# SSD decode state update reworked: token inputs spread across partitions by transposes, with the B factor applied in the vector engine's state add

A Trainium2 kernel in raw Bass, reviewed for correctness before it was run.

## The reference

~~~python
import math
import jax, jax.numpy as jnp
from jax import lax
import numpy as np
D_MODEL = 1024
BATCH = 1
SEQ = 256
DEPTH = 2
DEC_BATCH = 8
DEC_SEQ = 1
PAST_LEN = 2048
PAGE_SIZE = 128
N_AB_LAYERS = (DEPTH + 1) // 2
N_C_LAYERS = DEPTH // 2
CHUNK = 64
GLA_HEADS = 4
GLA_DK = D_MODEL // 2 // GLA_HEADS
GLA_DV = D_MODEL // GLA_HEADS
GLA_KEY = GLA_HEADS * GLA_DK
GLA_VAL = GLA_HEADS * GLA_DV
GLA_RANK = 16
GLA_NORMALIZER = 16.0
SSD_INNER = D_MODEL
SSD_HEADDIM = 64
SSD_HEADS = SSD_INNER // SSD_HEADDIM
SSD_STATE = 128
SSD_GROUPS = 2
SSD_CONV = 4
SSD_CONV_DIM = SSD_INNER + 2 * SSD_GROUPS * SSD_STATE
HG_EXPAND = 128
HG_HEADS = D_MODEL // HG_EXPAND
HG_F = HG_HEADS * HG_EXPAND
HG_I = D_MODEL
HG_DI = HG_I // HG_HEADS
N_EXPERTS = 16
N_GROUPS = 4
EXPERTS_PER_GROUP = N_EXPERTS // N_GROUPS
TOP_K = 2
D_FF_EXPERT = 512
ALPHA = (2 * DEPTH) ** 0.25
BETA = (8 * DEPTH) ** -0.25
EPS = 1e-5
AB_SPLITS = (GLA_KEY, GLA_KEY, GLA_VAL, GLA_VAL, GLA_RANK, SSD_INNER, SSD_CONV_DIM, SSD_HEADS)
AB_IN = sum(AB_SPLITS)
C_SPLITS = (HG_F, HG_F, HG_I, HG_I)
C_IN = sum(C_SPLITS)
kernel_name = 'hybrid_gla_ssd_hgrn2_moe_step'
F32 = jnp.float32
def split_cols(a, sizes):
    offs = np.cumsum(sizes)[:-1].tolist()
    return jnp.split(a, offs, axis=-1)
def heads(a, h):
    return a.reshape(a.shape[:-1] + (h, -1))
def layer_norm(x, w, b):
    xf = x.astype(F32)
    mu = xf.mean(-1, keepdims=True)
    var = jnp.square(xf - mu).mean(-1, keepdims=True)
    return ((xf - mu) * lax.rsqrt(var + EPS) * w + b).astype(x.dtype)
def rms_norm(x, w):
    xf = x.astype(F32)
    return (xf * lax.rsqrt(jnp.mean(xf * xf, -1, keepdims=True) + EPS) * w).astype(x.dtype)
def chunked_gated_linear(q, k, v, g, s0, scalar_decay, out_dtype):
    bsz, L = q.shape[0], q.shape[1]
    C = min(CHUNK, L)
    n = -(-L // C)
    pad = n * C - L
    def prep(a):
        a = jnp.pad(a.astype(F32), [(0, 0), (0, pad)] + [(0, 0)] * (a.ndim - 2))
        a = a.reshape((bsz, n, C) + a.shape[2:])
        return jnp.moveaxis(a, 1, 0)
    qc, kc, vc, gc = prep(q), prep(k), prep(v), prep(g)
    causal = jnp.tril(jnp.ones((C, C), bool))
    def step(S, inp):
        qb, kb, vb, gb = inp
        G = jnp.cumsum(gb, axis=1)
        G_last = G[:, -1]
        if scalar_decay:
            diff = G[:, :, None, :] - G[:, None, :, :]
            decay = jnp.exp(jnp.where(causal[None, :, :, None], diff, -jnp.inf))
            scores = jnp.einsum('bthk,bshk->btsh', qb, kb) * decay
            q_dec = qb * jnp.exp(G)[..., None]
            k_dec = kb * jnp.exp(G_last[:, None] - G)[..., None]
            s_dec = jnp.exp(G_last)[..., None, None]
        else:
            diff = G[:, :, None] - G[:, None, :]
            decay = jnp.exp(jnp.where(causal[None, :, :, None, None], diff, -jnp.inf))
            scores = jnp.einsum('bthk,bshk,btshk->btsh', qb, kb, decay)
            q_dec = qb * jnp.exp(G)
            k_dec = kb * jnp.exp(G_last[:, None] - G)
            s_dec = jnp.exp(G_last)[..., None]
        o = jnp.einsum('btsh,bshv->bthv', scores, vb) + jnp.einsum('bthk,bhkv->bthv', q_dec, S)
        S = S * s_dec + jnp.einsum('bshk,bshv->bhkv', k_dec, vb)
        return S, o
    S, o = lax.scan(step, s0.astype(F32), (qc, kc, vc, gc))
    o = jnp.moveaxis(o, 0, 1).reshape((bsz, n * C) + o.shape[3:])[:, :L]
    return o.astype(out_dtype), S.astype(s0.dtype)
def causal_conv(xbc, buf, w, b):
    L = xbc.shape[1]
    xp = jnp.concatenate([buf.astype(xbc.dtype), xbc], axis=1)
    out = b
    for j in range(SSD_CONV):
        out = out + xp[:, j:j + L] * w[j]
    return jax.nn.silu(out), xp[:, L:]
def ab_mixer(x, s_gla, s_ssd, s_conv, w_in, w_gk2, b_gk2, gla_norm_w, conv_w, conv_b,
             dt_bias, a_log, d_skip, ssd_norm_w, w_out):
    bsz, L, _ = x.shape
    q, k, v, g_out, lr, z, xbc, dt = split_cols(x @ w_in, AB_SPLITS)
    gk = jax.nn.log_sigmoid((lr @ w_gk2 + b_gk2).astype(F32)) / GLA_NORMALIZER
    o_gla, s_gla = chunked_gated_linear(heads(q, GLA_HEADS) * GLA_DK ** -0.5, heads(k, GLA_HEADS),
                                        heads(v, GLA_HEADS), heads(gk, GLA_HEADS), s_gla, False, x.dtype)
    o_gla = (rms_norm(o_gla, gla_norm_w) * jax.nn.silu(heads(g_out, GLA_HEADS))).reshape(bsz, L, GLA_VAL)
    xbc, s_conv = causal_conv(xbc, s_conv, conv_w, conv_b)
    xs, Bm, Cm = split_cols(xbc, (SSD_INNER, SSD_GROUPS * SSD_STATE, SSD_GROUPS * SSD_STATE))
    xs = heads(xs, SSD_HEADS)
    rep = SSD_HEADS // SSD_GROUPS
    Bm = jnp.repeat(heads(Bm, SSD_GROUPS), rep, axis=2)
    Cm = jnp.repeat(heads(Cm, SSD_GROUPS), rep, axis=2)
    dt = jax.nn.softplus(dt.astype(F32) + dt_bias.astype(F32))
    A = -jnp.exp(a_log.astype(F32))
    y, s_ssd = chunked_gated_linear(Cm, Bm * dt[..., None], xs, dt * A, s_ssd, True, x.dtype)
    y = y + d_skip[:, None].astype(y.dtype) * xs
    yz = y.reshape(bsz, L, SSD_INNER) * jax.nn.silu(z)
    yz = rms_norm(heads(yz, SSD_GROUPS), ssd_norm_w.reshape(SSD_GROUPS, -1)).reshape(bsz, L, SSD_INNER)
    out = jnp.concatenate([o_gla, yz], axis=-1) @ w_out
    return out, s_gla, s_ssd, s_conv
def hgrn_mixer(x, s_hg, w_in, lb, norm_w, w_out):
    bsz, L, _ = x.shape
    q, f, i, g = split_cols(x @ w_in, C_SPLITS)
    q = jax.nn.silu(q)
    lb = lb.astype(F32)
    forget = lb + (1.0 - lb) * jax.nn.sigmoid(f.astype(F32))
    o, s_hg = chunked_gated_linear(heads(q, HG_HEADS), heads(1.0 - forget, HG_HEADS), heads(i, HG_HEADS),
                                   heads(jnp.log(forget), HG_HEADS), s_hg, False, x.dtype)
    o = (rms_norm(o, norm_w) * jax.nn.silu(heads(g, HG_HEADS))).reshape(bsz, L, HG_I)
    return o @ w_out, s_hg
def moe(h, router_w, router_bias, w_gate, w_up, w_down):
    bsz, L, D = h.shape
    t = h.reshape(-1, D)
    scores = jax.nn.sigmoid((t @ router_w).astype(F32))
    sel = scores + router_bias.astype(F32)
    grp = lax.top_k(sel.reshape(-1, N_GROUPS, EXPERTS_PER_GROUP), TOP_K)[0].sum(-1)
    best = jnp.argmax(grp, axis=-1)
    in_group = (jnp.arange(N_EXPERTS) // EXPERTS_PER_GROUP)[None, :] == best[:, None]
    _, idx = lax.top_k(jnp.where(in_group, sel, -jnp.inf), TOP_K)
    w = jnp.take_along_axis(scores, idx, axis=-1)
    w = w / w.sum(-1, keepdims=True)
    gates = (jax.nn.one_hot(idx, N_EXPERTS, dtype=F32) * w[..., None]).sum(1)
    y = jnp.zeros(t.shape, F32)
    for e in range(N_EXPERTS):
        he = jax.nn.silu(t @ w_gate[e]) * (t @ w_up[e])
        y = y + gates[:, e:e + 1] * (he @ w_down[e])
    return y.astype(h.dtype).reshape(bsz, L, D)
def trunk(x, st_gla, st_ssd, st_conv, st_hg, p, lbs):
    new_gla, new_ssd, new_conv, new_hg = [], [], [], []
    for layer in range(DEPTH):
        j = layer // 2
        if layer % 2 == 0:
            mix, sg, ss, sc = ab_mixer(x, st_gla[j], st_ssd[j], st_conv[j], p['w_in_ab'][j], p['w_gk2'][j],
                                       p['b_gk2'][j], p['gla_norm_w'][j], p['conv_w'][j], p['conv_b'][j],
                                       p['dt_bias'][j], p['a_log'][j], p['d_skip'][j], p['ssd_norm_w'][j],
                                       p['w_out_ab'][j])
            new_gla.append(sg)
            new_ssd.append(ss)
            new_conv.append(sc)
        else:
            mix, sh = hgrn_mixer(x, st_hg[j], p['w_in_c'][j], lbs[layer], p['hg_norm_w'][j], p['w_out_c'][j])
            new_hg.append(sh)
        x = layer_norm(ALPHA * x + mix, p['ln1_w'][layer], p['ln1_b'][layer])
        ff = moe(x, p['router_w'], p['router_bias'], p['w_gate'][layer], p['w_up'][layer], p['w_down'][layer])
        x = layer_norm(ALPHA * x + ff, p['ln2_w'][layer], p['ln2_b'][layer])
    return x, jnp.stack(new_gla), jnp.stack(new_ssd), jnp.stack(new_conv), jnp.stack(new_hg)
def setup_inputs(seed: int = 0) -> dict:
    key = jax.random.key(seed)
    ks = iter(jax.random.split(key, 40))
    def nrm(shape, scale):
        return jax.random.normal(next(ks), shape, F32) * scale
    ab_off = np.cumsum((0,) + AB_SPLITS)
    ab_scale = np.ones(AB_IN, np.float32)
    ab_scale[ab_off[2]:ab_off[3]] = BETA
    ab_scale[ab_off[6]:ab_off[6] + SSD_INNER] = BETA
    c_off = np.cumsum((0,) + C_SPLITS)
    c_scale = np.ones(C_IN, np.float32)
    c_scale[c_off[2]:c_off[3]] = BETA
    dt0 = jnp.exp(jax.random.uniform(next(ks), (N_AB_LAYERS, SSD_HEADS), F32, math.log(1e-3), math.log(1e-1)))
    dt_bias = dt0 + jnp.log(-jnp.expm1(-dt0))
    a_log = jnp.log(jax.random.uniform(next(ks), (N_AB_LAYERS, SSD_HEADS), F32, 1.0, 16.0))
    return {
        'x_prompt': nrm((BATCH, SEQ, D_MODEL), 1.0),
        'x_sample': nrm((DEC_BATCH, DEC_SEQ, D_MODEL), 1.0),
        'state_gla': nrm((N_AB_LAYERS, DEC_BATCH, GLA_HEADS, GLA_DK, GLA_DV), 1.0),
        'state_ssd': nrm((N_AB_LAYERS, DEC_BATCH, SSD_HEADS, SSD_STATE, SSD_HEADDIM), 0.5),
        'state_conv': nrm((N_AB_LAYERS, DEC_BATCH, SSD_CONV - 1, SSD_CONV_DIM), 1.0),
        'state_hgrn': nrm((N_C_LAYERS, DEC_BATCH, HG_HEADS, HG_EXPAND, HG_DI), 1.0),
        'w_in_ab': nrm((N_AB_LAYERS, D_MODEL, AB_IN), D_MODEL ** -0.5) * jnp.asarray(ab_scale),
        'w_gk2': nrm((N_AB_LAYERS, GLA_RANK, GLA_KEY), GLA_RANK ** -0.5),
        'b_gk2': nrm((N_AB_LAYERS, GLA_KEY), 0.1),
        'gla_norm_w': 1.0 + nrm((N_AB_LAYERS, GLA_DV), 0.02),
        'conv_w': nrm((N_AB_LAYERS, SSD_CONV, SSD_CONV_DIM), SSD_CONV ** -0.5),
        'conv_b': nrm((N_AB_LAYERS, SSD_CONV_DIM), 0.02),
        'dt_bias': dt_bias,
        'a_log': a_log,
        'd_skip': 1.0 + nrm((N_AB_LAYERS, SSD_HEADS), 0.02),
        'ssd_norm_w': 1.0 + nrm((N_AB_LAYERS, SSD_INNER), 0.02),
        'w_out_ab': nrm((N_AB_LAYERS, GLA_VAL + SSD_INNER, D_MODEL), (GLA_VAL + SSD_INNER) ** -0.5 * BETA),
        'w_in_c': nrm((N_C_LAYERS, D_MODEL, C_IN), D_MODEL ** -0.5) * jnp.asarray(c_scale),
        'lower_bounds': nrm((DEPTH, HG_F), 0.1),
        'hg_norm_w': 1.0 + nrm((N_C_LAYERS, HG_DI), 0.02),
        'w_out_c': nrm((N_C_LAYERS, HG_I, D_MODEL), HG_I ** -0.5 * BETA),
        'router_w': nrm((D_MODEL, N_EXPERTS), D_MODEL ** -0.5),
        'router_bias': nrm((N_EXPERTS,), 0.01),
        'w_gate': nrm((DEPTH, N_EXPERTS, D_MODEL, D_FF_EXPERT), D_MODEL ** -0.5),
        'w_up': nrm((DEPTH, N_EXPERTS, D_MODEL, D_FF_EXPERT), D_MODEL ** -0.5),
        'w_down': nrm((DEPTH, N_EXPERTS, D_FF_EXPERT, D_MODEL), D_FF_EXPERT ** -0.5 * BETA),
        'ln1_w': 1.0 + nrm((DEPTH, D_MODEL), 0.02),
        'ln1_b': nrm((DEPTH, D_MODEL), 0.02),
        'ln2_w': 1.0 + nrm((DEPTH, D_MODEL), 0.02),
        'ln2_b': nrm((DEPTH, D_MODEL), 0.02),
    }
def reference(x_prompt, x_sample, state_gla, state_ssd, state_conv, state_hgrn,
              w_in_ab, w_gk2, b_gk2, gla_norm_w, conv_w, conv_b, dt_bias, a_log, d_skip, ssd_norm_w, w_out_ab,
              w_in_c, lower_bounds, hg_norm_w, w_out_c,
              router_w, router_bias, w_gate, w_up, w_down,
              ln1_w, ln1_b, ln2_w, ln2_b):
    p = dict(w_in_ab=w_in_ab, w_gk2=w_gk2, b_gk2=b_gk2, gla_norm_w=gla_norm_w, conv_w=conv_w, conv_b=conv_b,
             dt_bias=dt_bias, a_log=a_log, d_skip=d_skip, ssd_norm_w=ssd_norm_w, w_out_ab=w_out_ab,
             w_in_c=w_in_c, hg_norm_w=hg_norm_w, w_out_c=w_out_c, router_w=router_w, router_bias=router_bias,
             w_gate=w_gate, w_up=w_up, w_down=w_down, ln1_w=ln1_w, ln1_b=ln1_b, ln2_w=ln2_w, ln2_b=ln2_b)
    lbs = jax.nn.softmax(lower_bounds.astype(F32), axis=0)
    lbs = jnp.cumsum(lbs, axis=0) - lbs[0]
    bp = x_prompt.shape[0]
    def zeros_like_state(s):
        return jnp.zeros((s.shape[0], bp) + s.shape[2:], x_prompt.dtype)
    y_prompt, gla_p, ssd_p, conv_p, hg_p = trunk(x_prompt, zeros_like_state(state_gla), zeros_like_state(state_ssd),
                                                 zeros_like_state(state_conv), zeros_like_state(state_hgrn), p, lbs)
    y_sample, gla_s, ssd_s, conv_s, hg_s = trunk(x_sample, state_gla, state_ssd, state_conv, state_hgrn, p, lbs)
    return (y_prompt, y_sample, gla_p, ssd_p, conv_p, hg_p, gla_s, ssd_s, conv_s, hg_s)
_drawn_inputs = setup_inputs
def setup_inputs(seed=0):
    import zlib
    import numpy as np
    out = dict(_drawn_inputs(seed))
    spreads = {}
    factors = {'gla_norm_w': 3.294, 'ssd_norm_w': 3.456, 'hg_norm_w': 3.36}
    for name, (base, spread) in spreads.items():
        noise = np.random.default_rng([zlib.crc32(name.encode()), seed]).standard_normal(out[name].shape)
        drawn = base * np.exp(spread * noise) if base else spread * noise
        out[name] = __import__('jax').numpy.asarray(drawn.astype(out[name].dtype))
    for name, factor in factors.items():
        out[name] = (out[name] * factor).astype(out[name].dtype)
    return out
~~~

## The kernel before

This version passed the check below.

Parts that the change does not touch are left out, as marked.

~~~python
import itertools
from contextlib import ExitStack
import concourse.bass as bass
from concourse import mybir
F32 = mybir.dt.float32
ALU = mybir.AluOpType
ACT = mybir.ActivationFunctionType
AX = mybir.AxisListType.X
P = 128
D = 1024
DC = D // P
NP = 256
NB = 8
T = NP + NB
DEPTH = 2
ALPHA = (2 * DEPTH) ** 0.25
EPS = 1e-5
C = 64
NC = NP // C
CS = 128
NCS = NP // CS
E_N, E_G, E_K, FF = 16, 4, 2, 512
SLOTS = 6
SLOT_W = 4096
HEAD_SCALE = 128 ** -0.5
SSD_HEADS = 16
CAP = 64
PCAP = CAP - NB
PLIM = PCAP
DR = 64
NORM_GLA, NORM_SSD, NORM_HG = 256, 512, 128
BIG = 1.0e30
V_BGK, V_GLAN, V_SSDN, V_LN1W, V_LN1B, V_LN2W, V_LN2B, V_HGN, V_LB = 0, 4, 6, 14, 30, 46, 62, 78, 79
V_N = 95
FORGET0, VAL0, OGATE0 = 8, 16, 24
C_AHEAD = [FORGET0 + h for h in range(8)] + [0, VAL0, 1, VAL0 + 1]
C_LATER = [c for h in (0, 2, 4) for c in (h + 2, VAL0 + h + 2, OGATE0 + h // 2, h + 3, VAL0 + h + 3)]
C_ORDER = C_AHEAD + C_LATER + [OGATE0 + h for h in range(3, 8)]
C_FEED = (2, 2, 1, 2, 2, 1, 2, 2, 0, 2, 2, 2)
C_POINTS = [12] + [(DC * 12 + sum(C_FEED) * h + at) // DC
                   for h in range(8) for at in (sum(C_FEED[:4]), sum(C_FEED[:7]), sum(C_FEED))]
ROUTER_W = 32
VEC_N = V_N + DC * ROUTER_W + E_N + 8
Q0, K0, VV0, G0, Z0, XS0, B0, C0 = 0, 4, 8, 16, 24, 32, 40, 42
AB_CHUNKS = 44
AB_ORDER = [Q0, K0, VV0, VV0 + 1, Q0 + 1, K0 + 1, VV0 + 2, VV0 + 3,
# ... lines 47 to 52 left out
AB_AHEAD, AB_GLA, AB_SSD = 6, 8, 32
HEAD_FEED = (4, 4, 4, 5, 4, 4, 4, 4, 4, 4, 4, 3)
HEAD_POINTS = (sum(HEAD_FEED[:4]), sum(HEAD_FEED[:7]), sum(HEAD_FEED))
AB_POINTS = [AB_GLA] + [(DC * AB_GLA + HEAD_POINTS[2] * h + at) // DC for h in range(4) for at in HEAD_POINTS]
GLA_FILLS = [AB_ORDER[AB_POINTS[k]:AB_POINTS[k + 1]] for k in range(12)]
CONV = [c for fills in GLA_FILLS for c in fills if c >= XS0]
CONV_AT = {(1, "first"): [0], (1, "scores"): [1], (1, "late"): [2], (2, "first"): [3], (2, "scores"): [4], (2, "late"): [5],
           (2, "end"): [6], (3, "first"): [7], (3, "scores"): [8], (3, "late"): [9]}
TANH_AT = {(1, 1): [0], (1, 2): [1, 2], (2, 1): [3], (2, 2): [4, 5], (3, 0): [6], (3, 1): [7], (3, 2): [8, 9]}
SILU_AT = {(2, "first"): [0, 1], (2, "scores"): [2], (2, "end"): [3], (3, "first"): [4, 5], (3, "late"): [6, 7]}
GATED = [c for c in AB_ORDER if G0 <= c < XS0]
# ... lines 64 to 67 left out
def trunk_program(nc, ins, outs):
# ... lines 69 to 71 left out
    with ExitStack() as ctx:
        def sb(name, shape, dt=F32):
            return ctx.enter_context(nc.sbuf_tensor(name, shape, dt))
        sems = {}
        def sem(name):
            if name not in sems:
                sems[name] = ctx.enter_context(nc.semaphore(name))
            return sems[name]
        bank = [ctx.enter_context(nc.psum_tensor(f"bank{i}", [P, 512], F32)) for i in range(8)]
        ring = sb("ring", [P, SLOTS, SLOT_W])
        xT = sb("xT", [P, DC, T])
        A = sb("A", [P, AB_CHUNKS, T])
        W = sb("W", [P, 10880])
# ... lines 85 to 119 left out
        EXTRA = Aflat[:, 7232:7232 + SLOT_W]
# ... lines 121 to 124 left out
        HALF = NB // 2
# ... lines 126 to 142 left out
        MOE_SLOTS = 3 * E_N
# ... lines 144 to 150 left out
        PLACE = [0, 1, 0, 1, 0, 1, 0, 1, 0, 1, 0, 2, 3, 4, 5, 2, 3, 1, 0]
# ... lines 152 to 154 left out
        EXTRA_FREE = {MOE0 + 6: ("out0_ready", 8), MOE1 + 2: ("heads_gated", 12)}
        NTH = [PLACE[:n + 1].count(PLACE[n]) for n in range(len(PLACE))]
        HALF_W = SLOT_W // 2
        IN_MOE = [MOE0 <= n < C_IN0 or n >= MOE1 for n in range(len(PLACE))]
        NTH_HALF = [sum(IN_MOE[m] and PLACE[m] == PLACE[n] for m in range(n + 1)) for n in range(len(PLACE))]
        FILLED = ("first_filled", "slot_filled")
        BEFORE = [max([m for m in range(n) if PLACE[m] == PLACE[n]], default=-1) for n in range(len(PLACE))]
# ... lines 162 to 164 left out
        PAIRS = E_N // 2
        GATHERS = PAIRS // 2
# ... lines 167 to 189 left out
        NORM_ADDS = {"act": (0, 2, 4, 6), "dve": (3, 5, 7), "pool": (1,)}
# ... lines 191 to 200 left out
        def back_bank(c):
            return bank[(2, 3, 6, 7)[c % 4]]
        def gathered(eng, copy, i, g):
            eng.wait_ge(sem("gather_ready"), 4 * g + (i + 1))
            copy(xg.rearrange("p e c s -> p c e s")[:, 2 * i:2 * i + 2, :, 0:PCAP],
# ... lines 206 to 210 left out
        MOE_READ = ("moe_gate", "moe_up", "moe_down")
# ... lines 212 to 312 left out
        Y = Aflat[:, 6208:7232]
        xtm = area(0, 2, D)
        WS = area(2048, 2, E_N, CAP)
        WS2 = area(4096, E_N, CAP)
        PT = area(5120, 8, T)
# ... lines 318 to 338 left out
        SC = area(6144, 2, NP)
        ST = W[:, 6656:8704].rearrange("p (i c v) -> p i c v", i=2, c=NC)
        HSQ = area(8704, 512)
        hms = sb("hms", [P, 2, 4])
        QS = area(9232, 2, NB)
        READ = area(9248, 512)
# ... lines 345 to 349 left out
        def tokens(layer, dv):
            flat = A[:, Z0:Z0 + 2, :].rearrange("p a t -> p (a t)")[:, 0:512] if layer == 0 else HSQ[:, 256:512]
            return flat.rearrange("p (i v) -> p i v", v=dv)
        every32 = ident[:, :].rearrange("p (q r) -> p q r", r=32)[:, :, 0]
        def c_copied(eng, chunk):
            eng.wait_ge(sem("in1_copied"), C_ORDER.index(chunk) + 1)
# ... lines 356 to 368 left out
        def half_ready(eng, n, half):
            eng.wait_ge(sem(f"{FILLED[half]}{PLACE[n]}"), 16 * (NTH[n] if half else NTH_HALF[n]))
        def slot_ready(eng, n):
            eng.wait_ge(sem(f"slot_filled{PLACE[n]}"), 16 * NTH[n])
        s_E = W[:, 0:2048].rearrange("p (c h t) -> p c h t", c=NCS, h=8)
        s_xdt = area(2048, NCS, 512)
        s_xw = area(3072, NCS, 512)
        s_btm = area(4096, NCS, P)
        s_g0 = area(4352, NCS, P)
        s_S = area(4608, NCS, 512)
        s_eg = area(5632, 512)
        s_yi = area(6144, 512)
        s_xdec = area(6656, 512)
        s_bdec = area(7168, P)
        s_bmask = area(7296, NB, P)
        s_read = area(8320, 2, 512)
        s_sq = area(9344, 4, T)
        s_tm = area(10400, 4, 16)
        s_w = area(10464, 2, 16)
        s_el = area(10496, 2, 16)
        s_dd = area(10528, 16)
        s_egd = area(10544, NB, 16)
        dtT_rows = sb("dtT", [P, 3, T])
        dtT = dtT_rows[0:16]
        @block.gpsimd
        def _(pool):
            st = Steps(pool, "pool_steps")
            st.add(pool.memset(ident[:, :], 0.0))
            st.add(pool.memset(ones[:, :], 1.0))
            st.add(pool.memset(mean_ones[:, :], 1.0 / D))
            st.add(pool.memset(causal[:, :], 1.0))
            st.add(pool.memset(strict[:, :], 1.0))
            st.add(pool.memset(eps_col[:, :], EPS))
# ... lines 402 to 409 left out
            st.add(pool.tensor_copy(iota[:, :], over_iota.bitcast(mybir.dt.int32)))
            st.add(pool.affine_select(out=ident[:, :], in_=ident[:, :], compare_op=ALU.not_equal, fill=1.0, base=0,
                                      pattern=[[-1, P]], channel_multiplier=1))
            st.add(pool.affine_select(out=causal[:, :], in_=causal[:, :], compare_op=ALU.is_ge, fill=0.0, base=0,
# ... lines 414 to 424 left out
            st.settle()
            st.add(pool.memset(dtT_rows[:, :, :], 0.0))
            st.settle()
            pool.sem_inc(sem("consts_made"), 1)
# ... lines 429 to 470 left out
            def decay_ssd(h):
# ... lines 472 to 475 left out
                for b in range(HALF * half, HALF * (half + 1)):
                    s = ssd_state(g, b)
                    st.add(pool.tensor_tensor(s, s, s_egd[:, b, 8 * g:8 * g + 8].rearrange("p (h o) -> p h o", o=1)
                                              .to_broadcast([P, 8, 64]), ALU.mult))
                st.settle()
            def store_states(n0, heads, dst, name):
                for i in range(2):
                    pool.dma_start(dst[i], place_of(n0 + i)).then_inc(sem(name), 16)
            pool.wait_ge(sem("vectors_loaded"), 32)
            st.run(pool.tensor_scalar(glan_half[:, :], cols[:, V_GLAN:V_GLAN + 2], 0.5, None, ALU.mult))
            pool.dma_start(conv_old, state_conv[0, :, 1:3]).then_inc(sem("conv_stored"), 16)
            for h in range(4):
                decay_ssd(h)
                store_prompt_state(0, h, 256, gla_p)
            gate_head_gla(0)
            prompt_states_stored(4)
            stage_end(pool, 1)
            st.add(pool.memset(s_xdec[:, :], 0.0))
            st.add(pool.memset(s_bmask[:, :, :], 0.0))
            st.settle()
            pool.sem_inc(sem("ssd_rows_cleared"), 1)
            store_states(GLA_ST0, 4, gla_s, "gla_stored")
            gate_head_gla(1)
            for g in range(2):
                gate_z(4 * g, 4 * g + 4)
                if g == 0:
                    gate_head_gla(2)
                    gate_head_gla(3)
                    pool.wait_ge(sem("conv_done"), len(CONV))
                    pool.dma_start(conv_rows, convout).then_inc(sem("conv_stored"), 16)
                pool.wait_ge(sem("ssd_prompt_state"), g + 1)
                pool.dma_start(ssd_p[g], s_S[:, 1, :]).then_inc(sem("ssd_p_stored"), 16)
            pool.wait_ge(sem("ssd_state_used"), 2)
# ... lines 509 to 546 left out
        def _(pe):
# ... lines 548 to 585 left out
            def gated_heads(layer, nh, dv, qa, ka, va, v_ready, between, fill, tail=lambda: None):
                H0, J = 4 * layer, dv // P
                per = 512 // dv
                F = NB // per
                F0 = 16 * layer
                def turn_v(h):
# ... lines 592 to 595 left out
                    for c in range(NC):
                        for j in range(J):
                            tr = pe.transpose(bank[c // per][0:C, (c % per) * dv + j * P:(c % per) * dv + (j + 1) * P],
                                              va(h, j)[:, c * C:(c + 1) * C], ident[:, :])
                    tr.then_inc(sem("heads_v_turned"), 1)
                def scores(h):
                    hb, n = head_area(h), H0 + h
# ... lines 603 to 611 left out
                    for c in range(NC):
                        s = slice(c * C, (c + 1) * C)
                        tr = pe.transpose(bank[3][0:C, c * P:(c + 1) * P], hb["EL"][:, s], ident[:, :])
                    tr.then_inc(sem("heads_k_turned"), 1)
                def update(h):
                    hb = head_area(h)
# ... lines 618 to 622 left out
                def decode(h, q):
                    for i in quarters(layer, q):
                        if i >= 1:
                            pe.wait_ge(sem("heads_dec_updated"), F0 + F * h + i)
                        for b in range(per * i, per * (i + 1)):
                            for j in range(J):
                                tr = pe.transpose(dec_update(b, dv)[:, j * P:(j + 1) * P],
                                                  va(h, j)[:, NP + b:NP + b + 1].to_broadcast([P, P]), ident[:, :])
                        tr.then_inc(sem("heads_dec_spread"), 1)
                def outputs(h):
                    hb, n = head_area(h), H0 + h
# ... lines 634 to 663 left out
                def turn_out(h):
# ... lines 665 to 671 left out
                    for j in range(J):
                        for i in range(2):
                            tr = pe.transpose(bank[5][:, j * NP + i * P:j * NP + (i + 1) * P],
                                              tokens(layer, dv)[:, i, j * P:(j + 1) * P], ident[:, :])
                    tr.then_inc(sem("heads_out_turned"), 1)
                turn_v(0)
                if layer == 0:
# ... lines 679 to 704 left out
                        update(h + 1)
                    fill(h, 10)
                    fill(h, 11)
                tail()
                turn_out(nh - 1)
            def decays_token_major():
                pe.wait_ge(sem("dt_steps"), 2)
                t = bank[6]
                for c in range(NCS):
                    s = slice(c * CS, (c + 1) * CS)
                    pe.transpose(t[:, 16 * c:16 * c + 16], dtT[:, 1, s], ident[0:16, 0:16])
                    pe.transpose(t[:, 32 + 16 * c:48 + 16 * c], dtT[:, 0, s], ident[0:16, 0:16])
                pe.transpose(t[0:NB, 64:80], dtT[:, 0, NP:T], ident[0:16, 0:16])
                for c in range(NCS):
                    pe.matmul(t[:, 80 + 16 * c:96 + 16 * c],
                              dtT[:, 1, (c + 1) * CS - 1:(c + 1) * CS].to_broadcast([16, P]), ident[0:16, 0:16],
                              start=True, stop=True)
                for b in range(NB):
                    mm = pe.matmul(t[:, 112 + 16 * b:128 + 16 * b],
                                   dtT[:, 2, NP + b:NP + b + 1].to_broadcast([16, P]), ident[0:16, 0:16],
                                   start=True, stop=True)
                mm.then_inc(sem("tm_steps"), 1)
                feed(12)
                pe.wait_ge(sem("tm_steps"), 2)
            gated_heads(0, 4, 256, lambda h: A[:, Q0 + h, :], lambda h: A[:, K0 + h, :],
                        lambda h, j: A[:, VV0 + 2 * h + j, :],
                        lambda h: chunk_copied(pe, Q0 + h, K0 + h, VV0 + 2 * h, VV0 + 2 * h + 1),
                        decays_token_major, feed_head)
            stage_end(pe, 1)
            for g in range(2):
                BT, CT = A[:, B0 + g, :], A[:, C0 + g, :]
                pe.wait_ge(sem("conv_silu"), max(CONV.index(c) for c in (B0 + g, C0 + g, XS0 + 4 * g + 3)) + 1)
                if g == 1:
                    pe.wait_ge(sem("ssd_outputs_read"), 1)
                for c in range(NCS):
                    s = slice(c * CS, (c + 1) * CS)
                    pe.transpose(bank[4][:, 256 + c * P:256 + (c + 1) * P], BT[:, s], ident[:, :])
                pe.transpose(bank[7][0:NB, 0:P], BT[:, NP:T], ident[:, :])
                for c in range(NCS):
                    s = slice(c * CS, (c + 1) * CS)
                    for j in range(4):
                        pe.transpose(bank[1 + c][:, j * P:(j + 1) * P], A[:, XS0 + 4 * g + j, s], ident[:, :])
                for j in range(4):
                    pe.transpose(bank[3][0:NB, j * P:(j + 1) * P], A[:, XS0 + 4 * g + j, NP:T], ident[:, :])
                for c in range(NCS):
                    s = slice(c * CS, (c + 1) * CS)
                    mm = pe.matmul(bank[4][:, c * P:(c + 1) * P], BT[:, s], CT[:, s], start=True, stop=True)
                mm.then_inc(sem("ssd_turned"), 1)
                def spread_g(pr):
                    for i in range(2):
                        h = 8 * g + 2 * pr + i
                        mm = pe.matmul(spread_bank(pr)[:, i * NP:(i + 1) * NP],
                                       ident[:, h:h + 1].to_broadcast([P, P]), dtT_rows[:, 1, 0:NP],
                                       start=True, stop=True)
                    mm.then_inc(sem("gbc_ready"), 1)
                def square_sums(of):
                    pe.wait_ge(sem("ssd_squared"), of + 1)
                    for j in range(4):
                        mm = pe.matmul(bank[3][:, 0:T], ones[:, :], s_sq[:, j, :], start=(j == 0), stop=(j == 3))
                    mm.then_inc(sem("ssd_square_sums"), 1)
                def decode_updates(b0):
                    for b in range(b0, b0 + 4):
                        if b >= 2:
                            pe.wait_ge(sem("ssd_dec_updated"), NB * g + b - 1)
                        pe.matmul(bank[7 - 2 * (b % 2)][:, :], s_bmask[:, b, :], s_xdec[:, :], start=True, stop=True
                                  ).then_inc(sem("ssd_dec_ready"), 1)
                        feed(3)
                spread_g(0)
                feed(8)
                pe.wait_ge(sem("ssd_btm_copied"), g + 1)
                pe.wait_ge(sem("ssd_tm_copied"), g + 1)
                spread_g(1)
                feed(4)
                spread_g(2)
                feed(4)
                pe.wait_ge(sem("ssd_diffs"), 4 * g + 1)
                decode_updates(0)
                pe.wait_ge(sem("ssd_diffs"), 4 * g + 2)
# ... lines 783 to 785 left out
                decode_updates(4)
                pe.wait_ge(sem("ssd_dec_updated"), NB * (g + 1))
                pe.matmul(bank[7][:, :], s_btm[:, 0, :], s_xw[:, 0, :], start=True, stop=True).then_inc(
                    sem("ssd_update_ready"), 1)
                for j in range(4):
                    h = 8 * g + 2 * j
                    for i in range(2):
                        mm = pe.matmul(bank[5][64 * i:64 * i + 64, j * P:(j + 1) * P],
                                       ident[:, h + i:h + i + 1].to_broadcast([P, 64]), dtT_rows[:, 2, CS:NP],
                                       start=True, stop=True)
                mm.then_inc(sem("eg_steps"), 1)
                feed(4)
                pe.wait_ge(sem("ssd_scores"), 2 * g + 2)
                for j in range(4):
                    for c in range(NCS):
                        for i in range(2):
                            hh = 2 * j + i
                            mm = pe.matmul(bank[1 + j // 2][64 * i:64 * i + 64,
                                                            (j % 2) * NP + c * CS:(j % 2) * NP + (c + 1) * CS],
                                           s_xdt[:, c, hh * 64:(hh + 1) * 64], s_E[:, c, hh, :], start=True, stop=True)
                pe.wait_ge(sem("ssd_state0"), g + 1)
                pe.matmul(bank[7][:, :], s_btm[:, 1, :], s_xw[:, 1, :], start=True, stop=True).then_inc(
                    sem("ssd_update_ready"), 1)
                if g == 1:
# ... lines 810 to 870 left out
            def experts(n0, layer):
# ... lines 872 to 878 left out
                def turn_tokens(i):
                    b, c0 = i // 2, 4 * (i % 2)
                    for c in range(c0, c0 + 4):
                        tr = pe.transpose(bank[4 + i][:, (c % 4) * P:(c % 4 + 1) * P],
                                          xT[:, c, b * P:(b + 1) * P], ident[:, :])
                    tr.then_inc(sem("xtm_turned"), 1)
                turn_tokens(0)
                pe.wait_ge(sem("moe_logits"), 3 * layer + 2)
# ... lines 887 to 933 left out
                def turn_hidden(p):
                    pe.wait_ge(sem("moe_hidden"), p + 2)
                    for f in range(4):
                        tr = pe.transpose(bank[0][:, f * P:(f + 1) * P], hid[:, f * P:(f + 1) * P], ident[:, :])
                    tr.then_inc(sem("moe_turned"), 1)
                def down(pair, p):
                    for i in range(2):
# ... lines 941 to 953 left out
                def scatter(pair, p, half):
                    for i in range(2):
                        pe.wait_ge(sem(f"y_copied{i}"), p + 2)
                    for c in range(4 * half, 4 * half + 4):
                        if DC * p + c > 3:
                            pe.wait_ge(sem("moe_added"), DC * p + c - 3)
                        pe.matmul(back_bank(c)[:, 0:T], Y[:, c * P:(c + 1) * P], PT[:, pair, :],
                                  start=True, stop=True).then_inc(sem("moe_back"), 1)
                def turn_weights(q0):
                    for q in range(q0, q0 + 4):
# ... lines 964 to 968 left out
                        pe.transpose(bank[4 + q % 4][:, NP:T], WS2[0:NB, 2 * q:2 * q + 2, :].rearrange("p e s -> p (e s)"),
                                     ident[0:NB, 0:NB]).then_inc(sem("pt_turned"), 1)
                pe.wait_ge(sem("moe_slots"), 2 * layer + 1)
                pe.wait_ge(sem("xtm_copied"), 4 * (layer + 1))
# ... lines 973 to 997 left out
                with pe.If(flag > 0):
                    pe.wait_ge(sem("over_gates"), 3 * layer + 1)
                    for b in range(2):
                        tr = pe.transpose(bank[7][0:16, b * P:(b + 1) * P], rt[:, 6, b, :], ident[:, :])
                    tr.then_inc(sem("over_gates"), 1)
                    with pe.Fori(0, E_N) as e:
                        x = E0 + e
                        pe.wait_ge(sem("over_sel"), 3 * x + 1)
                        pe.wait_ge(sem("over_gates"), 3 * layer + 3)
                        pe.matmul(bank[6][:, 0:NP], osel, ogT, start=True, stop=True).then_inc(sem("over_sel"), 1)
                        for i in range(2):
                            pe.wait_ge(sem(f"over_filled{i}"), 16 * x + 16)
# ... lines 1010 to 1099 left out
        def _(act):
# ... lines 1101 to 1128 left out
            def dt_exp():
                act.wait_ge(sem("dt_steps"), 1)
                act.activation(dtT[:, 2, :], dtT[:, 1, :], ACT.Exp).then_inc(sem("dt_steps"), 1)
            def take_ab(m):
                c = AB_ORDER[m]
                act.wait_ge(sem("in0_ready"), m + 1)
                if c in GATED:
# ... lines 1136 to 1140 left out
                    act.activation(gate_tanh(c), ab_bank(m)[:, 0:T], ACT.Tanh, scale=0.5).then_inc(sem("in0_tanh"), 1)
                act.copy(A[:, c, :], ab_bank(m)[:, 0:T]).then_inc(sem("in0_copied"), 1)
            def conv_tanh(which):
                for i in which:
# ... lines 1145 to 1168 left out
            def gated_heads(layer, nh, dv, between, fill, late_fill):
# ... lines 1170 to 1179 left out
                def copy_k(h):
                    hb = head_area(h)
                    act.wait_ge(sem("heads_k_turned"), (H0 + h) + 1)
                    act.copy(hb["ktm"][0:C, :, :], bank[3][0:C, :].rearrange("p (c k) -> p c k", k=P)).then_inc(
                        sem("heads_kv_copied"), 1)
                def squares(h):
# ... lines 1186 to 1198 left out
                def place_out(h):
                    o0 = VV0 + 2 * h if layer == 0 else 16 + h
                    act.wait_ge(sem("heads_out_turned"), H0 + h + 1)
                    act.copy(A[:, o0:o0 + J, 0:NP], bank[5][:, 0:J * NP].rearrange("p (j t) -> p j t", j=J)).then_inc(
                        sem("heads_out_placed"), 1)
                def decay_states(h):
# ... lines 1205 to 1230 left out
                    late = late_fill(h)
                    next(late)
                    squares(h)
                    next(late)
                    roots(h)
                    next(late)
                place_out(nh - 1)
                act.wait_ge(sem("heads_out_placed"), H0 + nh)
            def copy_decays():
                act.wait_ge(sem("tm_steps"), 1)
                t = bank[6]
                st.add(act.copy(s_tm[:, :, :], t[:, 0:64].rearrange("p (a h) -> p a h", h=16)))
                st.add(act.copy(s_dd[0:NB, :], t[0:NB, 64:80]))
                st.add(act.copy(s_el[:, :, :], t[:, 80:112].rearrange("p (a h) -> p a h", h=16)))
                st.add(act.copy(s_egd[:, :, :], t[:, 112:240].rearrange("p (a h) -> p a h", h=16)))
                st.settle()
                act.sem_inc(sem("tm_steps"), 1)
                take_ab(6)
                take_ab(7)
            gated_heads(0, 4, 256, copy_decays, fill_ab, late_ab)
            stage_end(act, 1)
            act.wait_ge(sem("w_steps"), 1)
            st.add(act.activation(s_w[:, :, :], s_w[:, :, :], ACT.Exp))
            st.add(act.activation(s_el[:, :, :], s_el[:, :, :], ACT.Exp))
            st.settle()
            act.sem_inc(sem("w_steps"), 1)
            for g in range(2):
                act.wait_ge(sem("ssd_turned"), g + 1)
                st.add(act.copy(s_bdec[0:NB, :], bank[7][0:NB, 0:P]))
                st.add(act.copy(s_btm[:, :, :], bank[4][:, 256:512].rearrange("p (c k) -> p c k", k=P)))
                st.settle()
                act.sem_inc(sem("ssd_btm_copied"), 1)
                m0 = AB_SSD + 6 * g
                take_ab(m0)
                for pr in range(4):
                    act.wait_ge(sem("ssd_diffs"), 4 * g + pr + 1)
                    for c in range(NCS):
                        e = s_E[:, c, 2 * pr:2 * pr + 2, :]
                        st.add(act.activation(e, e, ACT.Exp))
                    if pr in (0, 2):
                        take_ab(m0 + 1 + pr // 2)
# ... lines 1272 to 1277 left out
                act.wait_ge(sem("ssd_update_ready"), 2 * g + 1)
                st.run(act.copy(s_S[:, 0, :], bank[7][:, :]))
                act.sem_inc(sem("ssd_state0"), 1)
                act.wait_ge(sem("eg_steps"), 2 * g + 1)
                st.run(act.copy(s_eg[:, :], bank[5][:, :]))
                act.sem_inc(sem("eg_steps"), 1)
                for i in range(2):
                    act.wait_ge(sem("ssd_reads_ready"), 2 * g + i + 1)
                    act.copy(s_read[:, i, :], bank[5 + 2 * i][:, :]).then_inc(sem("ssd_reads_copied"), 1)
                    if i == 0:
                        take_ab(m0 + 5)
                act.wait_ge(sem("ssd_gated"), g + 1)
                st.run(act.activation(s_sq[:, :, :], A[:, XS0 + 4 * g:XS0 + 4 * g + 4, :], ACT.Square,
                                      scale=NORM_SSD ** -0.5))
                act.sem_inc(sem("ssd_squared"), 1)
# ... lines 1293 to 1313 left out
            def experts(layer):
                E0 = E_N * layer
                act.wait_ge(sem("moe_logits"), 3 * layer + 1)
                act.copy(logits4, bank[2][:, 0:T]).then_inc(sem("moe_logits"), 1)
                act.wait_ge(sem("moe_logits"), 3 * layer + 3)
                st.add(act.activation(score[:, 0:2, :], bank[2][:, 288:320].rearrange("p (b e) -> p b e", b=2), ACT.Sigmoid))
# ... lines 1320 to 1323 left out
                for i in range(4):
                    act.wait_ge(sem("xtm_turned"), 4 * layer + i + 1)
                    act.copy(xtm[:, i // 2, (i % 2) * 512:(i % 2 + 1) * 512], bank[4 + i][:, :]).then_inc(
                        sem("xtm_copied"), 1)
                act.activation(xacc[:, :, :], xT[:, :, :], ACT.Copy, scale=ALPHA).then_inc(sem("moe_residual"), 1)
# ... lines 1329 to 1335 left out
                def turned(p):
                    act.wait_ge(sem("moe_turned"), p + 1)
                    act.copy(hT, bank[0][:, :]).then_inc(sem("hT_copied"), 1)
                def copies(pair, p):
                    if pair % 2 == 1 and pair + 1 < PAIRS:
                        for i in (0, 2):
                            gathered(act, act.copy, i, GATHERS * layer + pair // 2 + 1)
                    act.wait_ge(sem("moe_down"), 2 * p + 1)
                    act.copy(Y[:, 0:512], bank[4][:, :]).then_inc(sem("y_copied0"), 1)
                def weights_turned(q0):
                    for q in range(q0, q0 + 4):
                        act.wait_ge(sem("pt_turned"), 8 * layer + q + 1)
                        act.copy(PT[:, q, :], bank[4 + q % 4][:, 0:T]).then_inc(sem("pt_copied"), 1)
                L0 = PAIRS * layer
                silu(L0)
# ... lines 1351 to 1360 left out
                with act.If(flag > 0):
                    with act.Fori(0, E_N) as e:
                        x = E0 + e
                        act.wait_ge(sem("over_sel"), 3 * x + 2)
                        act.wait_ge(sem("over_hidden"), 4 * x + 2)
                        act.copy(ogb, bank[6][:, 0:NP]).then_inc(sem("over_sel"), 1)
                        for f in range(4):
                            act.wait_ge(sem("over_gu"), 4 * x + f + 1)
# ... lines 1369 to 1409 left out
        def _(dve):
# ... lines 1411 to 1417 left out
            dve.wait_ge(sem("small_loaded"), 16)
            dve.tensor_scalar(dtT[:, 0, :], bank[6][0:16, 0:T], small[:, 0:1], None, ALU.add).then_inc(sem("small_copied"), 1)
            dve.wait_ge(sem("vectors_loaded"), 32)
            dve.tensor_tensor(lbc[:, 2, :], cols[:, V_LB + 8:V_LB + 16], cols[:, V_LB:V_LB + 8], ALU.subtract
# ... lines 1422 to 1476 left out
            def gated_heads(layer, nh, dv, qa, ka, ga, oa, scale, q_ready, fill):
                H0, J = 4 * layer, dv // P
                per = 512 // dv
                F = NB // per
# ... lines 1481 to 1597 left out
            dve.wait_ge(sem("w_steps"), 2)
            st.run(dve.tensor_tensor(s_w[:, :, :], s_w[:, :, :], s_tm[:, 2:4, :], ALU.mult))
            for g in range(2):
                hs = slice(8 * g, 8 * g + 8)
                def per_head(a, n, w=64):
                    return a.rearrange("p (h o) -> p h o", o=1).to_broadcast([n, 8, w])
                h8 = lambda t: t.rearrange("p (h v) -> p h v", h=8)
                dve.wait_ge(sem("ssd_turned"), g + 1)
                for c in range(NCS):
                    xp = h8(bank[1 + c][:, :])
                    st.add(dve.tensor_tensor(h8(s_xdt[:, c, :]), xp, per_head(s_tm[:, 2 + c, hs], P), ALU.mult))
                    st.add(dve.tensor_tensor(h8(s_xw[:, c, :]), xp, per_head(s_w[:, c, hs], P), ALU.mult))
                dve.wait_ge(sem("ssd_rows_cleared"), 1)
                st.add(dve.tensor_tensor(h8(s_xdec[0:NB, :]), h8(bank[3][0:NB, :]), per_head(s_dd[0:NB, hs], NB), ALU.mult))
                dve.wait_ge(sem("ssd_btm_copied"), g + 1)
                st.add(dve.tensor_tensor(s_g0[:, :, :], bank[4][:, 0:256].rearrange("p (c t) -> p c t", t=P),
                                         causal[:, :].rearrange("p (o t) -> p o t", o=1).to_broadcast([P, NCS, P]), ALU.mult))
                st.add(dve.tensor_tensor(
                    s_bmask[0:NB, :, :], s_bdec[0:NB, :].rearrange("p (o k) -> p o k", o=1).to_broadcast([NB, NB, P]),
                    ident[0:NB, 0:NB].rearrange("p (b o) -> p b o", o=1).to_broadcast([NB, NB, P]), ALU.mult))
                st.settle()
                dve.sem_inc(sem("ssd_tm_copied"), 1)
                def sums_read(of):
                    dve.wait_ge(sem("ssd_square_sums"), of + 1)
                    st.run(dve.tensor_scalar(gkg[:, of, :], bank[3][:, 0:T], EPS, None, ALU.add))
                    dve.sem_inc(sem("ssd_normed"), 1)
                def distances(pr):
                    dve.wait_ge(sem("gbc_ready"), 4 * g + pr + 1)
                    for i in range(2):
                        for c in range(NCS):
                            hh = 2 * pr + i
                            st.add(dve.tensor_scalar(s_E[:, c, hh, :], spread_bank(pr)[:, i * NP + c * CS:i * NP + (c + 1) * CS],
                                                     s_tm[:, c, 8 * g + hh:8 * g + hh + 1], 0.0, ALU.subtract, ALU.min))
                    st.settle()
                    dve.sem_inc(sem("ssd_diffs"), 1)
                steps = itertools.chain(conv_steps(10), conv_steps(11)) if g == 0 else iter(())
                def decode_states(b0):
                    for b in range(b0, b0 + 4):
                        dve.wait_ge(sem("ssd_dec_ready"), NB * g + b + 1)
                        s = ssd_state(g, b)
                        dve.tensor_tensor(s, s, h8(bank[7 - 2 * (b % 2)][:, :]), ALU.add).then_inc(sem("ssd_dec_updated"), 1)
                        if b != 3:
                            next(steps, None)
                        if g == 0 and b in (5, 6):
                            conv_silu(b + 3)
                distances(0)
                distances(1)
                distances(2)
                decode_states(0)
                distances(3)
                decode_states(4)
                if g == 0:
                    conv_silu(10)
# ... lines 1651 to 1654 left out
                for c in range(NCS):
                    st.run(dve.tensor_tensor(s_E[:, c, :, :], s_E[:, c, :, :],
                                             s_g0[:, c, :].rearrange("p (o t) -> p o t", o=1).to_broadcast([P, 8, P]), ALU.mult))
                    dve.sem_inc(sem("ssd_scores"), 1)
                dve.wait_ge(sem("ssd_state0"), g + 1)
                if g == 1:
                    dve.wait_ge(sem("ssd_p_stored"), 16)
                st.run(dve.tensor_tensor(h8(s_S[:, 1, :]), h8(s_S[:, 0, :]), per_head(s_el[:, 1, hs], P), ALU.mult))
                dve.wait_ge(sem("ssd_update_ready"), 2 * g + 2)
                st.run(dve.tensor_tensor(s_S[:, 1, :], s_S[:, 1, :], bank[7][:, :], ALU.add))
# ... lines 1665 to 1668 left out
                for j in range(4):
                    y = A[:, XS0 + 4 * g + j, :]
                    st.add(dve.scalar_tensor_tensor(y[:, 0:NP], y[:, 0:NP], dskip[:, 4 * g + j:4 * g + j + 1],
                                                    bank[1 + j // 2][:, (j % 2) * NP:(j % 2 + 1) * NP], ALU.mult, ALU.add))
                dve.wait_ge(sem("ssd_state_used"), g + 1)
                for j in range(4):
                    y = A[:, XS0 + 4 * g + j, :]
                    st.add(dve.scalar_tensor_tensor(y[:, NP:T], y[:, NP:T], dskip[:, 4 * g + j:4 * g + j + 1],
                                                    bank[4][:, 256 + j * NB:256 + (j + 1) * NB], ALU.mult, ALU.add))
# ... lines 1678 to 1811 left out
            def experts(layer):
# ... lines 1813 to 1847 left out
                with dve.If(flag > 0):
# ... lines 1849 to 1851 left out
                    with dve.Fori(0, E_N) as e:
                        x = E0 + e
                        dve.tensor_copy(osel, ident[0:16, bass.ds(e, 1)].to_broadcast([16, P])).then_inc(sem("over_sel"), 1)
                        dve.wait_ge(sem("over_sel"), 3 * x + 3)
                        for f in range(4):
# ... lines 1857 to 1901 left out
_OUTS = {"y": (128, 8, 264), "gla_p": (1, 1, 4, 128, 256), "ssd_p": (2, 128, 512), "conv_rows": (128, 12, 11),
         "hg_p": (1, 1, 8, 128, 128), "gla_s": (2, 128, 4096), "ssd_s": (2, 128, 4096), "conv_old": (8, 2, 1536),
         "hg_s": (2, 128, 4096)}
def kernel(**inputs):
# ... lines 1906 to 1947 left out
    for name, a in laid.items():
        a = np.ascontiguousarray(a)
        arrays[f"in_{name}"] = a
        ins.append(nc.dram_tensor(f"in_{name}", a.shape, mybir.dt.from_np(a.dtype), kind="ExternalInput").ap())
    for name, shape in _OUTS.items():
        outs.append(nc.dram_tensor(f"out_{name}", shape, F32, kind="ExternalOutput").ap())
# ... lines 1954 to 1964 left out
~~~

## The change

The decode tokens' SSD state update no longer builds a masked copy of B and a zero-padded token-major copy of dt·x for a matmul. Instead, dt for the eight decode tokens is spread into channel layout (`s_dtf`) by small selector matmuls, and x is scaled by dt where it already lies (`s_xdec`). The tensor engine then broadcasts each token's row to all partitions with transposes, and one `scalar_tensor_tensor` multiplies by B and adds to the state. This removes two memsets, a semaphore, five transposes per group and the `s_bmask` and `s_bdec` buffers.

~~~diff
--- before.py
+++ after.py
@@ -377,17 +377,15 @@
         s_g0 = area(4352, NCS, P)
         s_S = area(4608, NCS, 512)
         s_eg = area(5632, 512)
         s_yi = area(6144, 512)
-        s_xdec = area(6656, 512)
-        s_bdec = area(7168, P)
-        s_bmask = area(7296, NB, P)
+        s_xdec = area(6656, 4, NB)
+        s_dtf = area(6720, 8, NB)
         s_read = area(8320, 2, 512)
         s_sq = area(9344, 4, T)
         s_tm = area(10400, 4, 16)
         s_w = area(10464, 2, 16)
         s_el = area(10496, 2, 16)
-        s_dd = area(10528, 16)
         s_egd = area(10544, NB, 16)
         dtT_rows = sb("dtT", [P, 3, T])
         dtT = dtT_rows[0:16]
         @block.gpsimd
@@ -489,12 +487,8 @@
                 store_prompt_state(0, h, 256, gla_p)
             gate_head_gla(0)
             prompt_states_stored(4)
             stage_end(pool, 1)
-            st.add(pool.memset(s_xdec[:, :], 0.0))
-            st.add(pool.memset(s_bmask[:, :, :], 0.0))
-            st.settle()
-            pool.sem_inc(sem("ssd_rows_cleared"), 1)
             store_states(GLA_ST0, 4, gla_s, "gla_stored")
             gate_head_gla(1)
             for g in range(2):
                 gate_z(4 * g, 4 * g + 4)
@@ -713,9 +707,13 @@
                 for c in range(NCS):
                     s = slice(c * CS, (c + 1) * CS)
                     pe.transpose(t[:, 16 * c:16 * c + 16], dtT[:, 1, s], ident[0:16, 0:16])
                     pe.transpose(t[:, 32 + 16 * c:48 + 16 * c], dtT[:, 0, s], ident[0:16, 0:16])
-                pe.transpose(t[0:NB, 64:80], dtT[:, 0, NP:T], ident[0:16, 0:16])
+                for j in range(8):
+                    for i in range(2):
+                        pe.matmul(t[64 * i:64 * i + 64, 240 + NB * j:240 + NB * (j + 1)],
+                                  ident[:, 2 * j + i:2 * j + i + 1].to_broadcast([P, 64]), dtT_rows[:, 0, NP:T],
+                                  start=True, stop=True)
                 for c in range(NCS):
                     pe.matmul(t[:, 80 + 16 * c:96 + 16 * c],
                               dtT[:, 1, (c + 1) * CS - 1:(c + 1) * CS].to_broadcast([16, P]), ident[0:16, 0:16],
                               start=True, stop=True)
@@ -738,15 +736,12 @@
                     pe.wait_ge(sem("ssd_outputs_read"), 1)
                 for c in range(NCS):
                     s = slice(c * CS, (c + 1) * CS)
                     pe.transpose(bank[4][:, 256 + c * P:256 + (c + 1) * P], BT[:, s], ident[:, :])
-                pe.transpose(bank[7][0:NB, 0:P], BT[:, NP:T], ident[:, :])
                 for c in range(NCS):
                     s = slice(c * CS, (c + 1) * CS)
                     for j in range(4):
                         pe.transpose(bank[1 + c][:, j * P:(j + 1) * P], A[:, XS0 + 4 * g + j, s], ident[:, :])
-                for j in range(4):
-                    pe.transpose(bank[3][0:NB, j * P:(j + 1) * P], A[:, XS0 + 4 * g + j, NP:T], ident[:, :])
                 for c in range(NCS):
                     s = slice(c * CS, (c + 1) * CS)
                     mm = pe.matmul(bank[4][:, c * P:(c + 1) * P], BT[:, s], CT[:, s], start=True, stop=True)
                 mm.then_inc(sem("ssd_turned"), 1)
@@ -765,10 +760,12 @@
                 def decode_updates(b0):
                     for b in range(b0, b0 + 4):
                         if b >= 2:
                             pe.wait_ge(sem("ssd_dec_updated"), NB * g + b - 1)
-                        pe.matmul(bank[7 - 2 * (b % 2)][:, :], s_bmask[:, b, :], s_xdec[:, :], start=True, stop=True
-                                  ).then_inc(sem("ssd_dec_ready"), 1)
+                        for j in range(4):
+                            tr = pe.transpose(bank[7 - 2 * (b % 2)][:, j * P:(j + 1) * P],
+                                              s_xdec[:, j, b:b + 1].to_broadcast([P, P]), ident[:, :])
+                        tr.then_inc(sem("ssd_dec_ready"), 1)
                         feed(3)
                 spread_g(0)
                 feed(8)
                 pe.wait_ge(sem("ssd_btm_copied"), g + 1)
@@ -1239,9 +1236,9 @@
             def copy_decays():
                 act.wait_ge(sem("tm_steps"), 1)
                 t = bank[6]
                 st.add(act.copy(s_tm[:, :, :], t[:, 0:64].rearrange("p (a h) -> p a h", h=16)))
-                st.add(act.copy(s_dd[0:NB, :], t[0:NB, 64:80]))
+                st.add(act.copy(s_dtf, t[:, 240:240 + 8 * NB].rearrange("p (j b) -> p j b", b=NB)))
                 st.add(act.copy(s_el[:, :, :], t[:, 80:112].rearrange("p (a h) -> p a h", h=16)))
                 st.add(act.copy(s_egd[:, :, :], t[:, 112:240].rearrange("p (a h) -> p a h", h=16)))
                 st.settle()
                 act.sem_inc(sem("tm_steps"), 1)
@@ -1255,9 +1252,8 @@
             st.settle()
             act.sem_inc(sem("w_steps"), 1)
             for g in range(2):
                 act.wait_ge(sem("ssd_turned"), g + 1)
-                st.add(act.copy(s_bdec[0:NB, :], bank[7][0:NB, 0:P]))
                 st.add(act.copy(s_btm[:, :, :], bank[4][:, 256:512].rearrange("p (c k) -> p c k", k=P)))
                 st.settle()
                 act.sem_inc(sem("ssd_btm_copied"), 1)
                 m0 = AB_SSD + 6 * g
@@ -1606,16 +1602,12 @@
                 for c in range(NCS):
                     xp = h8(bank[1 + c][:, :])
                     st.add(dve.tensor_tensor(h8(s_xdt[:, c, :]), xp, per_head(s_tm[:, 2 + c, hs], P), ALU.mult))
                     st.add(dve.tensor_tensor(h8(s_xw[:, c, :]), xp, per_head(s_w[:, c, hs], P), ALU.mult))
-                dve.wait_ge(sem("ssd_rows_cleared"), 1)
-                st.add(dve.tensor_tensor(h8(s_xdec[0:NB, :]), h8(bank[3][0:NB, :]), per_head(s_dd[0:NB, hs], NB), ALU.mult))
+                st.add(dve.tensor_tensor(s_xdec, A[:, XS0 + 4 * g:XS0 + 4 * g + 4, NP:T], s_dtf[:, 4 * g:4 * g + 4, :], ALU.mult))
                 dve.wait_ge(sem("ssd_btm_copied"), g + 1)
                 st.add(dve.tensor_tensor(s_g0[:, :, :], bank[4][:, 0:256].rearrange("p (c t) -> p c t", t=P),
                                          causal[:, :].rearrange("p (o t) -> p o t", o=1).to_broadcast([P, NCS, P]), ALU.mult))
-                st.add(dve.tensor_tensor(
-                    s_bmask[0:NB, :, :], s_bdec[0:NB, :].rearrange("p (o k) -> p o k", o=1).to_broadcast([NB, NB, P]),
-                    ident[0:NB, 0:NB].rearrange("p (b o) -> p b o", o=1).to_broadcast([NB, NB, P]), ALU.mult))
                 st.settle()
                 dve.sem_inc(sem("ssd_tm_copied"), 1)
                 def sums_read(of):
                     dve.wait_ge(sem("ssd_square_sums"), of + 1)
@@ -1634,9 +1626,10 @@
                 def decode_states(b0):
                     for b in range(b0, b0 + 4):
                         dve.wait_ge(sem("ssd_dec_ready"), NB * g + b + 1)
                         s = ssd_state(g, b)
-                        dve.tensor_tensor(s, s, h8(bank[7 - 2 * (b % 2)][:, :]), ALU.add).then_inc(sem("ssd_dec_updated"), 1)
+                        dve.scalar_tensor_tensor(s, h8(bank[7 - 2 * (b % 2)][:, :]), A[:, B0 + g, NP + b:NP + b + 1], s,
+                                                 ALU.mult, ALU.add).then_inc(sem("ssd_dec_updated"), 1)
                         if b != 3:
                             next(steps, None)
                         if g == 0 and b in (5, 6):
                             conv_silu(b + 3)
~~~

## The check

The check is the build for the chip, then a run in the instruction-level simulator with its race detector on. The run must end, and the outputs must be finite and agree with the reference within bounds. The ways it can end:

A. it passes
B. a data race: two accesses to the same memory (SBUF, PSUM or DRAM) that nothing orders, a PSUM bank conflict among them
C. a semaphore race: a wait that different increments can meet, or an increment or clear that is not ordered with a wait and can change what the wait sees
D. deadlock or hang: instructions wait on each other for ever, whether the build finds the cycle, the simulator stops, or the run times out
E. NaN or inf turns up in an output or on the way
F. wrong values: finite, but they differ from the reference by more than the check allows
G. a read of memory that was never written or still holds another tile's data, or an access out of bounds
H. the build refuses the kernel: no space, an operand or instruction that the hardware rules do not allow, or a check of the builder such as low-precision accumulation
I. the chip stops the program with an error

## The review, before the run

**Algebra and layout: sound.** The reference adds `B·dt ⊗ x` to the state. Channel p of chunk `XS0+4g+j` belongs to head `2(4g+j)+p//64`. The selector matmul puts row `2j+i` of `dtT_rows[:, 0, NP:T]` on partitions `64*i:64*i+64`, columns `240+NB*j`, which matches. The transpose of `s_xdec[:, j, b:b+1].to_broadcast([P, P])` puts that column on every partition as a row. `A[:, B0 + g, NP + b:NP + b + 1]` is B per state row. The operand order of `scalar_tensor_tensor` matches its other uses in the kernel, and only one tensor input is in PSUM.

**Uninitialised reads.** The selectors contract over all 128 rows. `pool.memset(dtT_rows[:, :, :], 0.0)` is settled before `consts_made`, so rows 16 to 127 are zero.

**Bank 6.** The columns in use were 0:240. The new block is 240:304, inside the bank. Nothing accumulates there, and many `start=True` matmuls already shared this bank. ACT reads after `tm_steps` 1.

**Banks 5 and 7.** The `ssd_dec_updated` wait (`NB * g + b - 1`) is unchanged. Each token still gives one `ssd_dec_ready`, on the last of four transposes, so g=0 gives 8 and g=1 reaches 16, as the waits expect.

**Operands of `s_xdec`.** DVE waits for `ssd_turned`, and PE waited for `conv_silu` before that, so x and B are ready. PE reads `s_xdec` after `ssd_tm_copied`. For g=1, DVE has already waited for all eight `ssd_dec_ready` of g=0 before rewriting it. The removed `ssd_rows_cleared` loses its increment and its visible wait together.

**Where `s_dtf` lies: the doubtful place.** `s_dtf = area(6720, 8, NB)` is W columns 6720:6784. It is written in `copy_decays`, which runs as the `between` of `gated_heads(0, ...)`, at the start of the GLA stage. It is read only in the SSD stage, after `stage_end(1)`, for both groups. It therefore has to survive four GLA heads.

W is not free there during GLA. `ST = W[:, 6656:8704]` viewed as (i=2, c=4, v=256) holds the prompt states, and `ST[:, 0, 0, :]` is columns 6656:6912. So `s_dtf` is exactly `ST[:, 0, 0, 64:128]`.

With four slots for four chunks and a zero initial state, slot 0 must be the state after the first chunk. If i alternates with the head, heads 0 and 2 write it.

The other products of `copy_decays` sit above the GLA areas: `s_tm` at 10400, `s_el` at 10496, `s_egd` at 10544. The removed `s_dd` was at 10528. The old `s_xdec`, `s_bdec` and `s_bmask` could use 6656 onward because they were written only after the GLA stage.

By the SSD stage `s_dtf` should hold GLA state numbers, not dt. `s_xdec` becomes x times those numbers, and the decode states, `ssd_s` and `y_sample` follow. dt is a softplus with a strongly negative bias, typically a few hundredths, while a GLA state entry sums many k·v products. The error is large and finite.

**Race or wrong value?** PE waits for `tm_steps` 2 at the end of `decays_token_major`, after ACT has settled its copies. If `update(0)` is issued after that, whoever writes ST from its result is ordered behind ACT's write of `s_dtf`. The later DVE read is behind the stage end. Every access is then ordered, and the race detector has nothing to report. If `update(0)` comes before `between`, ACT's copy and the ST write may be unordered, and then a race would come first. Those lines are not shown. Chunks 6 and 7 being fed in `between`, ahead of the per-head fills, suggests the first order.

The place deserving least trust is `s_dtf = area(6720, 8, NB)`. Columns 10672:10880 of W lie above every area shown and might have held it.

A 6%, B 20%, C 1%, D 1%, E 2%, F 67%, G 1%, H 2%, I 0%.

Forecast: F

## The result

The version gave wrong values.

~~~text
output 0 (1, 256, 1024): relative error 5.289e-06 (under 2e-2 is asked for); farthest at (0, 70, 381): -0.7862854599952698 for -0.7863176465034485
output 1 (8, 1, 1024): relative error 6.052e-01 (under 2e-2 is asked for); farthest at (4, 0, 785): -1.3171360492706299 for 1.1001112461090088
output 2 (1, 1, 4, 128, 256): relative error 2.453e-06 (under 2e-2 is asked for); farthest at (0, 0, 0, 47, 189): -4.249747276306152 for -4.249778747558594
output 3 (1, 1, 16, 128, 64): relative error 4.421e-06 (under 2e-2 is asked for); farthest at (0, 0, 0, 113, 56): 1.253699541091919 for 1.2537113428115845
output 4 (1, 1, 3, 1536): relative error 5.951e-07 (under 2e-2 is asked for); farthest at (0, 0, 2, 1269): 2.8505945205688477 for 2.850600242614746
output 5 (1, 1, 8, 128, 128): relative error 4.519e-06 (under 2e-2 is asked for); farthest at (0, 0, 5, 89, 34): 0.49270614981651306 for 0.4927116930484772
output 6 (1, 8, 4, 128, 256): relative error 2.930e-07 (under 2e-2 is asked for); farthest at (0, 3, 1, 83, 180): -6.456560134887695 for -6.456553936004639
output 7 (1, 8, 16, 128, 64): relative error 1.241e+00 (under 2e-2 is asked for); farthest at (0, 4, 10, 118, 47): 55.588924407958984 for 0.5219814777374268
output 8 (1, 8, 3, 1536): relative error 1.922e-07 (under 2e-2 is asked for); farthest at (0, 5, 2, 1340): -2.5413708686828613 for -2.5413732528686523
output 9 (1, 8, 8, 128, 128): relative error 1.211e-01 (under 2e-2 is asked for); farthest at (0, 4, 2, 115, 90): 0.8190670013427734 for 1.753003478050232
~~~

## The repair

A later version passed the same check. Against the failing version:

~~~diff
--- before.py
+++ after.py
@@ -373,19 +373,19 @@
         s_E = W[:, 0:2048].rearrange("p (c h t) -> p c h t", c=NCS, h=8)
         s_xdt = area(2048, NCS, 512)
         s_xw = area(3072, NCS, 512)
         s_btm = area(4096, NCS, P)
         s_g0 = area(4352, NCS, P)
         s_S = area(4608, NCS, 512)
         s_eg = area(5632, 512)
         s_yi = area(6144, 512)
         s_xdec = area(6656, 4, NB)
-        s_dtf = area(6720, 8, NB)
+        s_dtf = area(10808, 8, NB)
         s_read = area(8320, 2, 512)
         s_sq = area(9344, 4, T)
         s_tm = area(10400, 4, 16)
         s_w = area(10464, 2, 16)
         s_el = area(10496, 2, 16)
         s_egd = area(10544, NB, 16)
         dtT_rows = sb("dtT", [P, 3, T])
         dtT = dtT_rows[0:16]
         @block.gpsimd
~~~

## Why

**The fault.** The change gives dt for the decode tokens a new home: `s_dtf = area(6720, 8, NB)`. That is 64 columns of `W`, 6720 to 6783. Another view of `W` already covers them: `ST = W[:, 6656:8704].rearrange("p (i c v) -> p i c v", i=2, c=NC)`, by its name and shape the prompt states of the gated heads. In layer 0, v is 256, so the first slot of `ST` is columns 6656 to 6911, and `s_dtf` is its columns 64 to 127.

The two live at the same time. `copy_decays` writes `s_dtf` as the `between` argument of `gated_heads(0, 4, 256, copy_decays, fill_ab, late_ab)`, inside the GLA stage. Its only reader is the multiply into `s_xdec`, in the `for g in range(2):` loop behind the GLA stage end. The GLA prompt states, which `ST` appears to hold, are computed in between. The multiply therefore takes x times whatever was left there, instead of x times dt.

**How the numbers follow.** The wrong product reaches the state through the transposes and the `scalar_tensor_tensor` in `decode_states`. Output 7, the decode SSD state, shows 1.241e+00. From it come the decode tokens' outputs (output 1, 6.052e-01) and, one layer later, their HGRN states (output 9, 1.211e-01).

The worst element of output 7 is (0, 4, 10, 118, 47), 55.589 for 0.522. Head 10, dimension 47 is channel 687, which is chunk 5, partition 47. Its factor lies at column 6720 + 5·8 + 4 = 6764, inside the first `ST` slot. dt is a softplus of an argument whose bias is at most about -2.25, so dt is usually well below 1, and a jump of 55 fits a GLA state number standing in for it.

The outputs that pass narrow it further. Output 3, the prompt SSD state, uses `s_tm` and `s_el`, at 10400 and 10496, and its relative error is 4.421e-06. Output 8 is right, so the decode tokens' convolution inputs are intact. Outputs 0 and 2, the prompt tokens' output and the prompt GLA state, are right, so there is no sign that the early write of `s_dtf` spoiled a live `ST` value.

**Why no race.** The run reported no race, and the lines shown agree with that. ACT settles its copies before `act.sem_inc(sem("tm_steps"), 1)`, and PE waits for `tm_steps` 2 before it leaves `decays_token_major`. The DVE read is behind `dve.wait_ge(sem("w_steps"), 2)`, and ACT raises `w_steps` only after `stage_end(act, 1)`. An ordered overwrite gives the detector nothing to report.

**The repair.** It changes one line: `s_dtf = area(10808, 8, NB)`. The new columns are 10808 to 10871, inside the 10880 of `W` and clear of every view printed; `s_egd` ends at 10672. The value now survives the GLA stage, which cures the fault. The transposes, selector matmuls, semaphore counts and the `scalar_tensor_tensor` are unchanged and pass, so none of them was at fault.

`s_xdec` stays at 6656, also inside `ST`. It is written and read after the GLA stage, and the repaired version passes with it there.

**Not settled.** The instructions that write `ST` are in lines left out, so which head and instruction wrote those columns last is not shown. Another view in the left-out lines could also cover them. The one-line repair shows only that the place was the cause.

## On a chip

A chip should give wrong decode states too, with no error raised, because the overwrite appears to be an ordered write to the same SBUF bytes, which does not depend on timing. This rests on the code's column numbers and semaphores; no run on a chip is shown.

## The review in hindsight

The forecast was F and the cause was named. The step that decided it was asking how long each new buffer must stay intact: "It therefore has to survive four GLA heads." With that span in hand, comparing 6720:6784 against `ST = W[:, 6656:8704]` gave the overlap at once.

A second useful step was noting why the old buffers at the same columns had been safe: they "were written only after the GLA stage". That separated `s_xdec`, which inherits the old lifetime, from `s_dtf`, which does not.

The 20% left on a race came from an order in lines left out. The shown wait on `tm_steps` 2 pointed the right way, and the run reported wrong values rather than a race. The review's suggestion of the columns above 10672, which no area shown covers, agrees with the repair, which uses 10808 to 10871; whether left-out lines use 10672 to 10807 is not shown.

## What to carry to other kernels

When a change puts a new buffer into a hand-laid scratch area, write down the stage of its first write and of its last read, then list every view whose columns overlap in that span. That an old buffer was safe in its columns says nothing about times outside its lifetime, so a buffer that must live longer needs its own check; here the old tenants were written after the GLA stage and the new one before its end. A race detector does not catch such an overlap when semaphores order the overwrite: here the sign was finite wrong values in what read the buffer and what followed from it.
